# A change to a kernel

A Trainium2 kernel in Tile. Each change is traced through the code before it is run; then its result is given, and at the end why.

## The inputs

From the reference program:

~~~python
D_MODEL = 1024
BATCH = 1
SEQ = 1024
DEPTH = 2
DEC_BATCH = 8
DEC_SEQ = 1
PAST_LEN = 8192
PAGE_SIZE = 128
N_META = 16
N_MIXERS = 2
N_SSD_LAYERS = (DEPTH + 1) // 2
N_LRU_LAYERS = DEPTH // 2
CONV_WIDTH = 4
EPS = 1e-6
SSD_EXPAND = 2
D_INNER = SSD_EXPAND * D_MODEL
SSD_HEAD_DIM = 64
SSD_HEADS = D_INNER // SSD_HEAD_DIM
SSD_GROUPS = 8
SSD_HPG = SSD_HEADS // SSD_GROUPS
SSD_STATE = 128
SSD_CHUNK = 128
SSD_CONV_DIM = D_INNER + 2 * SSD_GROUPS * SSD_STATE
SSD_IN_DIM = D_INNER + SSD_CONV_DIM + SSD_HEADS
D_RNN = D_MODEL
LRU_BLOCKS = 8
LRU_BLOCK_W = D_RNN // LRU_BLOCKS
LRU_C = 8.0
D_FF = 4 * D_MODEL
kernel_name = "hybrid_ssd_rglru_decode_step"
~~~

The reference program's inputs, by name, type and shape:

~~~text
x_prompt: float32 [1, 1024, 1024]
x_sample: float32 [8, 1, 1024]
state_ssd_conv: float32 [1, 8, 3, 4096]
state_ssd_h: float32 [1, 8, 32, 64, 128]
state_lru_conv: float32 [1, 8, 3, 1024]
state_lru_h: float32 [1, 8, 1024]
meta_tokens: float32 [16, 1024]
norm_mix_pre: float32 [2, 1024]
norm_mix_post: float32 [2, 1024]
norm_ffn_pre: float32 [2, 1024]
norm_ffn_post: float32 [2, 1024]
ssd_w_in: float32 [1, 1024, 6176]
ssd_conv_w: float32 [1, 4, 4096]
ssd_conv_b: float32 [1, 4096]
ssd_dt_bias: float32 [1, 32]
ssd_a_log: float32 [1, 32]
ssd_d: float32 [1, 32]
ssd_norm: float32 [1, 2048]
ssd_w_out: float32 [1, 2048, 1024]
lru_w_in: float32 [1, 1024, 2048]
lru_b_in: float32 [1, 2048]
lru_conv_w: float32 [1, 4, 1024]
lru_conv_b: float32 [1, 1024]
lru_w_a: float32 [1, 8, 128, 128]
lru_b_a: float32 [1, 1024]
lru_w_x: float32 [1, 8, 128, 128]
lru_b_x: float32 [1, 1024]
lru_lambda: float32 [1, 1024]
lru_w_out: float32 [1, 1024, 1024]
lru_b_out: float32 [1, 1024]
ffn_w1: float32 [2, 1024, 4096]
ffn_w2: float32 [2, 4096, 1024]
~~~

## The kernel

This version passes the check below. Parts that the changes do not touch are left out, as marked.

~~~python
from contextlib import ExitStack
import numpy as np
import concourse.bass as bass
import concourse.tile as tile
from concourse import mybir
from concourse._compat import with_exitstack
from concourse.masks import make_identity
F32 = mybir.dt.float32
F16 = mybir.dt.float16
I32 = mybir.dt.int32
AF = mybir.ActivationFunctionType
OP = mybir.AluOpType
AX = mybir.AxisListType
PSUM = bass.MemoryType.PSUM
DRAM = bass.MemoryType.DRAM
RED = bass.bass_isa.ReduceOp
EXPSET = "natural_log_exp_and_others"
P = 128
D = 1024
KT = 8
NB = 8
NMETA = 16
SEQ = 1024
# ... lines 24 to 29 stand in the diff
SW = 256
EXPMASK = 0x7F800000
# ... lines 32 to 36 left out
_o = 0
for _n, _w in SMALL:
# ... lines 39 to 44 stand in the diff
    def tile(self, shape, dt, name=None):
        n = 1
        for x in shape[1:]:
            n *= x
        for f in self.free:
            t, o = f
            if o + n <= t.shape[-1]:
                f[1] = o + n
                v = t[:shape[0], o:o + n]
                return v if len(shape) == 2 else v.rearrange("p (a b) -> p a b", a=shape[1])
        raise ValueError("no room")
# ... lines 56 to 83 left out
class Body:
# ... lines 85 to 97 left out
    def tab(self, *args, **kw):
        if self.last_tab is None or self.nc.scalar.hold:
            self.last_tab = self.nc.scalar.activation(*args, **kw)
        else:
            with self.tc.issue_after(self.last_tab.ins):
                self.last_tab = self.nc.scalar.activation(*args, **kw)
# ... lines 104 to 109 left out
    def setup(self):
# ... lines 111 to 113 left out
        self.upool = ctx.enter_context(tc.tile_pool(name="u", bufs=1))
        self.ws = ctx.enter_context(tc.tile_pool(name="ws", bufs=2))
        self.wh = ctx.enter_context(tc.tile_pool(name="wh", bufs=5))
        self.dram = ctx.enter_context(tc.tile_pool(name="dram", bufs=1, space=DRAM))
        self.psp = ctx.enter_context(tc.tile_pool(name="ps", bufs=1, space=PSUM))
        c = self.const
        self.table(EXPSET)
        sm = c.tile([P, NSMALL], F32, name="sm")
        nc.sync.dma_start(sm, self.a["small"])
        self.sm = sm
        self.v = {n: sm[:, o:o + w] for n, (o, w) in SOFF.items()}
        self.ident = c.tile([P, P], F32, name="ident")
# ... lines 126 to 150 left out
                                    sg[:, i:i + 1], None, op0=OP.mult)
        self.ngs = c.tile([P, 16], F32, name="ngs")
# ... lines 153 to 163 stand in the diff
        sp += x(0) + [(a["w_dt"], "a", 32)]
        for g in range(G - 1):
            sp += x(g + 1) + z(g)
        sp += z(G - 1) + [(a["w_ssd_out"][s], "a") for s in range(8)]
# ... lines 168 to 184 left out
    def mm(self):
        t = self.mmtags[self.mmi % len(self.mmtags)]
        self.mmi += 1
        return self.psp.tile([P, 512], F32, tag=t, name="mm")
# ... lines 189 to 197 left out
    def load_strip(self, src, cols=SW):
        st = self.ws.tile([P, KT * cols], F32, tag="ws", name="ws")
# ... lines 200 to 206 left out
        inv = ty.tile([P, 1], F32, tag="winv", name="winv", bufs=8)
# ... lines 208 to 221 left out
    def wconv(self, st, kind, cols=SW):
        nc, ty = self.nc, self.tiny
        w = self.wh.tile([P, 2, KT * cols], F16, tag="wh", name="wh") if kind != "g" else None
# ... lines 225 to 248 left out
        s, inv, gb = self.strip_scale(rm)
# ... lines 250 to 258 left out
        def load(src, kind, cols=SW):
# ... lines 260 to 294 left out
        self.nc.vector.tensor_tensor(t, inv, ainv, op=OP.mult)
        return t
    def bundle(self, ps, w, m, act, c, kts=range(KT), first=True, last=True):
        nc = self.nc
        n = 3 * len(kts)
        i = 0
        for k in kts:
            whi = w[:, 0, k, m * P:(m + 1) * P]
            wlo = w[:, 1, k, m * P:(m + 1) * P]
            ahi, alo = act(k, c)
            for l, r in ((whi, ahi), (whi, alo), (wlo, ahi)):
# ... lines 306 to 319 stand in the diff
        r = pool.tile([P, CW], F32, tag="rstd", name="rstd", bufs=2)[:, :w]
        self.tab(r, ps[:, :w], AF.Ln, bias=self.eps, scale=1.0 / n)
        self.tab(r, r, AF.Exp, scale=-0.5)
        return r
    def add_square(self, ss, x, first, pool):
        nc = self.nc
        if first:
            nc.scalar.activation(ss, x, AF.Square)
        else:
# ... lines 329 to 340 stand in the diff
                nc.vector.scalar_tensor_tensor(uf[:, k], x[kk], self.gps[:, 8 * i + kk:8 * i + kk + 1], r,
                                               op0=OP.mult, op1=OP.mult)
            nc.scalar.activation(hi[:, ks], uf, AF.Copy)
            nc.vector.tensor_tensor(lo[:, ks], uf, hi[:, ks], op=OP.subtract)
            yield
    def boundary(self, m, ss, xc, piece, ipost, xdst, ipre, U, pool):
        nc = self.nc
        c, lo, hi = piece
        n = hi - lo
        gp = self.v["gpost"][:, 8 * ipost:8 * ipost + 8]
        yield
        r = self.rstd(ss, D, pool, n)
# ... lines 353 to 359 stand in the diff
                    nc.gpsimd.tensor_tensor(m[:, k], m[:, k], r, op=OP.mult)
                    nc.gpsimd.tensor_tensor(xc[:, k], xc[:, k], m[:, k], op=OP.add)
                else:
                    nc.vector.scalar_tensor_tensor(m[:, k], m[:, k], gp[:, k:k + 1], r, op0=OP.mult, op1=OP.mult)
                    nc.vector.tensor_tensor(xc[:, k], xc[:, k], m[:, k], op=OP.add)
                if k % 2:
                    nc.sync.dma_start(dst[:, k - 1:k + 1], xc[:, k - 1:k + 1])
# ... lines 367 to 384 stand in the diff
        pool = self.bnd
# ... lines 386 to 394 stand in the diff
            if c == 2:
                self.ahead = 2
            if lo:
                xc = pool.tile([P, 4, CW], F32, tag="uf", name="xc").rearrange("p k c -> p (k c)")
                xc = xc[:, :KT * n].rearrange("p (k c) -> p k c", k=KT)
            else:
                xc = pool.tile([P, KT, CW], F32, tag="xc", name="xc")[:, :, :n]
            nc.sync.dma_start(xc, xsrc[c].rearrange("p (k c) -> p k c", k=KT)[:, :, lo:hi])
            ss = pool.tile([P, CW], F32, tag="ss", name="ss", bufs=2)[:, :n]
            m = self.u_rows(U, c)[:, :, lo:hi]
            if pre is not None:
                pre(c, m)
            part = lambda k, c: tuple(z[:, lo:hi] for z in act(k, c))
            pss = {}
            if c == 0 and split0:
                for mm in range(KT):
                    pss[mm] = self.mm()
                    self.bundle(pss[mm][:, :n], ws[mm // 2][0], mm % 2, part, c, kts=range(split0), last=False)
                    self.tick()
            for mm in range(KT):
                w, inv = ws[mm // 2]
                if mm in pss:
                    ps = pss[mm]
                    self.bundle(ps[:, :n], w, mm % 2, part, c, kts=range(split0, KT), first=False)
                else:
                    ps = self.mm()
                    self.bundle(ps[:, :n], w, mm % 2, part, c)
                evac(piece, mm, ps[:, :n], inv, m[:, mm])
                self.add_square(ss, m[:, mm], mm == 0, pool)
                self.tick()
            self.lanes.append(self.boundary(m, ss, xc, piece, ipost, xdst[c], ipre, U, pool))
# ... lines 426 to 428 left out
    def first_phase(self, strips, act, evac):
        for cc in ((0, 1), (2,)):
# ... lines 431 to 434 left out
                self.drain()
            for s, w in enumerate(strips):
# ... lines 437 to 444 stand in the diff
        nc, tc = self.nc, self.tc
        a, v = self.a, self.v
# ... lines 447 to 454 stand in the diff
                self.rows, self.tmp = rows, tmp
                self.conv = {}
                self.zt = {}
                px = self.start(U)
                dtt = Carve([rows.tile([P, 2, T], F32, tag="yf", name="dtt", bufs=2)
                             .rearrange("p t c -> p (t c)") for _ in range(2)])
                dtp = self.dt_phase(U, dts, dtt, self.wneed())
# ... lines 462 to 464 left out
                for _ in px:
# ... lines 466 to 508 left out
        with tc.tile_pool(name="hb", bufs=1, reuse_waits="tile") as hb:
            self.half_b(hb)
        ysctx.close()
    def start_x(self, c):
        rows = self.rows
        room = None
        if c == 1:
            x = [rows.tile([P, E + 3], F32, tag="conv", name="xc", bufs=8)[:, :3 * CW] for _ in range(3)]
        else:
            nm, n = ("z", 1) if c else ("yf", 2)
            x = [rows.tile([P, 2, T], F32, tag=nm, name="xc", bufs=n).rearrange("p t c -> p (t c)")]
            if c:
                x.append(rows.tile([P, E + 3], F32, tag="pre", name="xc", bufs=2)[:, :2 * CW])
            else:
# ... lines 523 to 529 stand in the diff
            n = min(t.shape[1], KT - len(out))
# ... lines 531 to 542 stand in the diff
            else:
# ... lines 544 to 552 stand in the diff
                nc.vector.scalar_tensor_tensor(ufs[h][:, k], x[kk], self.gps[:, kk:kk + 1], r, op0=OP.mult, op1=OP.mult)
        yield
        for h in range(2):
            ks = slice(4 * h, 4 * h + 4)
            nc.scalar.activation(U[:, 0, ks, cs], ufs[h], AF.Copy)
        yield
        for h, eng in enumerate((nc.gpsimd if c == 0 else nc.vector, nc.vector)):
            ks = slice(4 * h, 4 * h + 4)
            eng.tensor_tensor(U[:, 1, ks, cs], ufs[h], U[:, 0, ks, cs], op=OP.subtract)
        yield
    def start(self, U):
        nc, rows, tmp, wl = self.nc, self.rows, self.tmp, self.wl
# ... lines 565 to 567 left out
        sq = [rows.tile([P, E + 3], F32, tag=t, name="sq", bufs=n) for t, n in (("conv", 8), ("pre", 2))]
        sq = [t[:, i * CW:(i + 1) * CW] for t in sq for i in range(3)]
        sq.append(tmp.tile([P, CW], F32, tag="gsq", name="sq", bufs=2))
        uf = tmp.tile([P, 2, 8, 128], F32, tag="h0", name="uf").rearrange("p t b n -> p (t b n)")[:, :4 * CW]
        ufs = [uf.rearrange("p (k c) -> p k c", k=4), room]
# ... lines 573 to 582 left out
    def dt_phase(self, U, dts, dtt, w):
        nc, v = self.nc, self.v
        w, inv, _ = w
        inv = self.undo(inv, self.ginv[:, 0:1])
        ps = self.mm()
# ... lines 588 to 612 left out
        cs = dts.tile([P, 9, 32], F32, name="cs")
# ... lines 614 to 641 left out
        for q, (src, nm) in enumerate(((dt[:8, 9], "dtfm"), (dec, "decfm"))):
            nc.tensor.transpose(fps[:32, 8 * q:8 * q + 8], src, self.ident[:8, :8])
            hb = dtt.tile([32, 16, 8], F32, name=f"hb{q}")
# ... lines 645 to 650 left out
        self.dt, self.cs, self.ncs, self.ecd, self.es, self.dtd = dt, cs, ncs, ecd, es, dtd
    def softplus(self, out, x, pool, n, parts=1):
# ... lines 653 to 655 left out
        self.tab(e, e, AF.Exp, scale=-1.0)
        w = n // parts
        ps = [tuple(t[:, i * w:(i + 1) * w] for t in (out, x, e, d, z)) for i in range(parts)]
        for _, _, e, d, z in ps:
            nc.vector.tensor_scalar(d, e, 2.0, None, op0=OP.add)
        for _, _, e, d, z in ps:
            nc.vector.reciprocal(d, d)
        for _, _, e, d, z in ps:
            nc.vector.tensor_tensor(e, e, d, op=OP.mult)
        for _, _, e, d, z in ps:
            nc.vector.tensor_tensor(z, e, e, op=OP.mult)
        yield
        for _, _, e, d, z in ps:
            nc.vector.tensor_scalar(d, z, 2.0 / 17, None, op0=OP.mult)
        for c in (15, 13, 11, 9, 7, 5, 3, 1):
            for _, _, e, d, z in ps:
                nc.vector.scalar_tensor_tensor(d, d, 2.0 / c, z if c > 1 else e, op0=OP.add, op1=OP.mult)
        for o, x, e, d, z in ps:
            nc.vector.scalar_tensor_tensor(o, x, 0.0, d, op0=OP.max, op1=OP.add)
    def evac_ext(self, pre, ps, c, inv, bias=0.0):
        nc = self.nc
        if c == 0:
            dst = pre[:, 0:32].rearrange("p (b s) -> p b s", s=4)[:, :, 3]
# ... lines 679 to 685 stand in the diff
        nc = self.nc
        nc.scalar.activation(out, pre[:, 3:3 + E], AF.Identity, scale=w4[:, 3:4], bias=b1)
        for k in range(3):
            nc.vector.scalar_tensor_tensor(out, pre[:, k:k + E], w4[:, k:k + 1], out, op0=OP.mult, op1=OP.add)
        nc.gpsimd.tensor_copy(cvo[:, 0:3], pre[:, 1072:1075])
        nc.gpsimd.tensor_copy(cvo[:, 3:27].rearrange("p (b s) -> p b s", s=3),
                              pre[:, 0:32].rearrange("p (b s) -> p b s", s=4)[:, :, 1:4])
    def new_pre(self, state, tag="pre", bufs=2):
        nc = self.nc
        pre = self.rows.tile([P, E + 3], F32, tag=tag, name="pre", bufs=bufs)
        nc.gpsimd.tensor_copy(pre[:, 0:32].rearrange("p (b s) -> p b s", s=4)[:, :, 0:3],
                              state.rearrange("p (b s) -> p b s", s=3))
        nc.gpsimd.memset(pre[:, 32:35], 0.0)
        return pre
    def proj_x(self, g, start=False):
        nc, v = self.nc, self.v
        if start:
            st = self.yspool.tile([P, 4 * T], F16, tag="ysp", name="cst0").bitcast(F32)[:, :96]
# ... lines 704 to 709 left out
        def tile(j, pre):
            out = self.rows.tile([P, E + 3], F32, tag="conv", name="conv", bufs=8)[:, :E]
            rows.append(out)
            ti = 4 * g + j
            self.conv_tile(pre, out, v["cw"][:, 4 * ti:4 * ti + 4], v["cb"][:, ti:ti + 1], cvo[:, j])
            if j == 3:
                nc.gpsimd.dma_start(self.a["ssd_conv_o"][g], cvo)
        def strip():
            w, inv, _ = self.wneed()
            return w, self.undo(inv, self.ginv[:, 0:1])
        if start:
            pres = [self.new_pre(st[:, j], "conv", 8) for j in range(4)]
            yield
            ws = []
            for c in range(3):
                for j in range(4):
                    if c == 0 and j % 2 == 0:
# ... lines 727 to 733 stand in the diff
                        self.tick()
                    yield
        else:
            for s in range(2):
                w, inv = strip()
                for m in range(2):
                    j = 2 * s + m
# ... lines 741 to 747 stand in the diff
                        self.tick()
                        yield
        self.conv[g] = rows
    def silu_x(self, g):
        for r in self.conv[g]:
            self.tab(r, r, AF.Silu)
    def silu_z(self, g):
        self.tab(self.zt[g], self.zt[g], AF.Silu)
    def proj_z(self, g):
        nc = self.nc
        z = self.rows.tile([P, 2, T], F32, tag="z", name="z", bufs=1)
        self.zt[g] = z
        w, inv, _ = self.wneed()
        inv = self.undo(inv, self.ginv[:, 0:1])
# ... lines 762 to 769 stand in the diff
        if g + 1 < G:
            yield from self.proj_x(g + 1)
            yield from self.proj_z(g)
        else:
            yield from self.proj_z(g)
            yield from self.half_a()
    def ssd_group(self, g):
        nc, v, psp, tmp = self.nc, self.v, self.psp, self.tmp
        x0, x1, Bf, Cf = self.conv.pop(g)
        xs = (x0, x1)
        yf = self.rows.tile([P, 2, T], F32, tag="yf", name="yf", bufs=2)
        self.yfs[g] = yf
        hs = slice(4 * g, 4 * g + 4)
        ident, tri = self.ident, self.tri
        S = {}
# ... lines 785 to 792 left out
        def pe_a(i, cb):
            Q, tt, es, _ = dims(i)
            tp = psp.tile([P, 512], F32, tag="tp", name="tp")
# ... lines 796 to 799 left out
        def spread(i):
            Q, tt, es, _ = dims(i)
            L = tmp.tile([P, 4, 128], F32, tag="L", name="L", bufs=2)
# ... lines 803 to 805 left out
        def ew_a(i, tp, cb):
            Q, tt, es, _ = dims(i)
            xdt = tmp.tile([P, 4, 64], F32, tag="xdt", name="xdt", bufs=2)
            xdd = tmp.tile([P, 4, 64], F32, tag="xdd", name="xdd", bufs=2)
            L = S.pop(("L", i))
# ... lines 811 to 824 left out
        def pe_b(i):
            Q, tt, es, _ = dims(i)
            xdt, xdd, L, Bt = S.pop(i)
# ... lines 828 to 835 left out
        def ew_b(i, st, yo):
            Q, tt, es, _ = dims(i)
            hn = tmp.tile([P, 4, 64], F32, tag="hst", name="hst", bufs=2)
            yt = tmp.tile([P, 256], F32, tag="yt", name="yt", bufs=2)
# ... lines 840 to 842 left out
            else:
                nc.gpsimd.tensor_tensor(hn, hst[0], self.ecd[:, tt, hs, None].to_broadcast([P, 4, 64]), op=OP.mult)
                nc.vector.tensor_tensor(fl(hn), fl(hn), st[:, :256], op=OP.add)
                nc.vector.tensor_tensor(yt.rearrange("p (h d) -> p h d", h=4),
                                        yo[:, :256].rearrange("p (h d) -> p h d", h=4),
                                        self.es[:, tt, hs, None].to_broadcast([P, 4, 64]), op=OP.mult)
                nc.vector.tensor_tensor(yt, yt, yo[:, 256:], op=OP.add)
            hst[0] = hn
            S["y", i] = yt
        def pe_c(i, cb):
            Q = dims(i)[0]
            yt = S.pop(("y", i))
            for t in range(2):
                nc.tensor.transpose(cb[:, 128 + 128 * t:128 + 128 * t + Q], yt[:Q, 128 * t:128 * t + 128],
                                    ident[:Q, :Q])
        def ew_c(i, cb):
            Q, tt, es, c0 = dims(i)
# ... lines 860 to 865 stand in the diff
            nc.gpsimd.tensor_tensor(hv, hv, dv[:, :, None].to_broadcast([P, 16, 128]), op=OP.mult)
            xd = tmp.tile([P, 2, 8], F32, tag="xds", name="xds")
            for t in range(2):
                nc.vector.tensor_tensor(xd[:, t], xs[t][:, 0:32:4], self.dtfm[:, 2 * g + t], op=OP.mult)
# ... lines 870 to 885 stand in the diff
                    nc.vector.scalar_tensor_tensor(Bb, h0[:, t, b], 1.0, Cb, op0=OP.mult, op1=OP.mult,
                                                   accum_out=ys[:, t, b:b + 1])
            if b2 == 3:
                nc.gpsimd.dma_start(self.a["ssd_h_s"][g], h0)
        def sample_c():
            for t in range(2):
                nc.vector.scalar_tensor_tensor(yf[:, t, 0:8], xs[t][:, 0:32:4],
                                               v["dsk"][:, 2 * g + t:2 * g + t + 1], S["ys"][:, t],
                                               op0=OP.mult, op1=OP.add)
        n = 9
        spread(0)
        for i in range(n + 2):
            if i + 1 < n:
# ... lines 899 to 906 stand in the diff
            if i < n:
# ... lines 908 to 911 left out
                ew_b(i - 1, *rb)
# ... lines 913 to 918 stand in the diff
            if i == 8:
                sample_c()
            yield
        nc.gpsimd.dma_start(self.a["ssd_h_p"][g], hst[0])
    def group_norm(self, g):
# ... lines 924 to 943 stand in the diff
            nc.scalar.activation(ysp[:, :, 0, cs], yf[:, :, cs], AF.Copy)
            nc.vector.tensor_tensor(ysp[:, :, 1, cs], yf[:, :, cs], ysp[:, :, 0, cs], op=OP.subtract)
        if g < G - 1:
# ... lines 947 to 968 stand in the diff
        nc = self.nc
# ... lines 970 to 981 stand in the diff
            ws.append((w, self.undo(inv, self.ginv[:, 4:5])))
        def pre(c, m):
# ... lines 984 to 990 stand in the diff
        ctx = ExitStack()
        fp = ctx.enter_context(tc.tile_pool(name=f"ffn{l}", bufs=1, reuse_waits="tile"))
        acc = fp.tile([P, 3, KT, CW], F32, tag="acc", name="acc")
        for b in range(4):
# ... lines 995 to 1006 stand in the diff
                s0 = 3
            for s in range(s0, 4):
                w = self.wneed()
# ... lines 1010 to 1017 stand in the diff
                for s in range(4):
                    w, inv, _ = self.wneed()
# ... lines 1020 to 1031 stand in the diff
                def evac2(piece, mm, ps, inv, o):
                    c, lo, hi = piece
                    nc.vector.scalar_tensor_tensor(o, ps, inv, acc[:, c, mm, lo:hi], op0=OP.mult, op1=OP.add)
                ws = [self.wneed()[:2] for _ in range(4)]
# ... lines 1036 to 1042 stand in the diff
    def lru(self):
        nc, tc, ty = self.nc, self.tc, self.tiny
        a, v = self.a, self.v
        sctx = ExitStack()
        sm = sctx.enter_context(tc.tile_pool(name="lsm", bufs=1, reuse_waits="tile"))
        lc = sm.tile([P, 8, 9], F32, name="lhout")
        cst = sm.tile([P, 8, 24], F32, name="lcst")
        nc.sync.dma_start(cst, a["lru_cst"])
        cvo = sm.tile([P, 8, 27], F32, name="lcvo")
        one = lambda n, w=1: sm.tile([P, w], F32, name=n)
        spn, ngl, a8, n8, mx = (one(n, 8) for n in ("spn", "ngl", "a8", "n8", "mx"))
        nc.vector.tensor_scalar(ngl, v["lam"], -1.0, None, op0=OP.mult)
        for _ in self.softplus(spn, ngl, sm, 8):
            pass
# ... lines 1057 to 1063 stand in the diff
        xr, pres = {}, {}
        def xr_evac(s, w, m, c, ps):
            j = 2 * s + m
            if j not in pres:
                pres[j] = self.new_pre(cst[:, j], "xr", 8) if s < 3 else self.new_pre(cst[:, j])
            self.evac_ext(pres[j], ps, c, w[1], v["lbin"][:, j:j + 1])
            if c == 2:
                out = lp.tile([P, E + 3], F32, tag="xr", name="xr", bufs=8)[:, :E]
                self.conv_tile(pres[j], out, v["lcw"][:, 4 * j:4 * j + 4], v["lcb"][:, j:j + 1], cvo[:, j])
                nc.vector.tensor_reduce(mx[:, j:j + 1], out, axis=AX.X, op=OP.max, apply_absolute_value=True)
                xr[j] = out
        def strip():
            w, inv, _ = self.wneed()
# ... lines 1077 to 1079 left out
        lq = pctx.enter_context(tc.tile_pool(name="lpair", bufs=1, reuse_waits="tile"))
        hdone = set()
        def pair_lane():
            gw = E // 4
            for p2 in range(4):
# ... lines 1085 to 1101 left out
                    th = lq.tile([P, E], F32, tag="rt", name="rt", bufs=2)
# ... lines 1103 to 1116 left out
                for j in js:
# ... lines 1118 to 1120 left out
                    nc.vector.tensor_tensor_scan(h[:, 32:], av[:, 32:], bt[:, 32:], 0.0, op0=OP.mult, op1=OP.add)
                    hs = h[:, 0:32:4]
                    nc.vector.tensor_tensor(hs, av[:, 0:32:4], v["lh0"][:, 8 * j:8 * j + 8], op=OP.mult)
                    nc.vector.tensor_tensor(hs, hs, bt[:, 0:32:4], op=OP.add)
# ... lines 1125 to 1127 left out
                hdone.add(p2)
        self.lanes.append(pair_lane())
        w = strip()
# ... lines 1131 to 1138 stand in the diff
        nc.vector.tensor_reduce(bx[:, 0:1], mx, axis=AX.X, op=OP.max)
        nc.vector.tensor_reduce(bx[:, 1:2], v["lh0"], axis=AX.X, op=OP.max, apply_absolute_value=True)
# ... lines 1141 to 1143 left out
        nc.vector.scalar_tensor_tensor(hb, gx[:, 0:1], 32.3, gx[:, 1:2], op0=OP.mult, op1=OP.add)
        nc.vector.tensor_scalar(yb, gx[:, 2:3], self.gbound[:, 2:3], 32.0, op0=OP.mult, op1=OP.mult)
        nc.vector.tensor_tensor(yb, yb, gx[:, 3:4], op=OP.add)
        nc.vector.tensor_tensor(yb, yb, hb, op=OP.mult)
        nc.vector.tensor_scalar(yb, yb, 1.01, None, op0=OP.mult)
        sy, py = self.pow2(yb, 1, sm, "y")
        yinv = one("yinv")
        nc.vector.tensor_scalar(yinv, py, 2.0 ** -14, None, op0=OP.mult)
        def y_lane(p2):
# ... lines 1153 to 1155 left out
            for j in js:
                gt = Y[:, j].bitcast(F32).rearrange("p s c -> p (s c)")
                self.tab(gt, gt, AF.Gelu_apprx_tanh)
            yield
# ... lines 1160 to 1169 stand in the diff
        for s in range(4):
            w = strip()
            for m in range(2):
                j = 2 * s + m
# ... lines 1174 to 1181 stand in the diff
        self.drain()
        nc.gpsimd.dma_start(a["lru_h_o"], lc)
        pctx.close()
# ... lines 1185 to 1191 stand in the diff
        for s in range(4):
            w, inv, _ = self.wneed()
            ws.append((w, self.undo(inv, yinv)))
        self.last_phase(ws, yact, 2, self.xd[1], self.xd[2], 3, evac2, split0=6)
# ... lines 1196 to 1204 left out
def _strips(w, ns):
    k, n = w.shape
    return np.ascontiguousarray(w.reshape(k // P, P, ns, n // ns).transpose(2, 1, 0, 3).reshape(ns, P, -1))
def _fm(x):
    n = x.shape[-1] // P
    return np.moveaxis(x.reshape(x.shape[:-1] + (n, P)), (-1, -2), (0, 1))
# ... lines 1211 to 1218 stand in the diff
        idx += list(range(xo, xo + 256)) + list(range(bo, bo + 128)) + list(range(co, co + 128))
        idx += list(range(256 * g, 256 * g + 256))
# ... lines 1221 to 1224 left out
    for g in range(G):
# ... lines 1226 to 1228 left out
    o["w_ssd_out"] = np.concatenate([_strips(wo[:1024], 4), _strips(wo[1024:], 4)], 0)
    o["w_lru_in"] = np.concatenate([_strips(i["lru_w_in"][0][:, 1024:], 4), _strips(i["lru_w_in"][0][:, :1024], 4)], 0)
    o["w_lru_out"] = _strips(i["lru_w_out"][0], 4)
    o["w_ab"] = np.ascontiguousarray(np.stack([i["lru_w_a"][0].transpose(1, 0, 2), i["lru_w_x"][0].transpose(1, 0, 2)], 2))
# ... lines 1233 to 1238 left out
    h0 = i["state_ssd_h"][0].reshape(NB, G, 2, P, P)
    o["ssd_h0"] = np.ascontiguousarray(h0.transpose(1, 3, 2, 0, 4))
    bc = lambda x: np.broadcast_to(x, (P, x.size))
    pre = [i["norm_mix_pre"][0], i["norm_ffn_pre"][0], i["norm_mix_pre"][1], i["norm_ffn_pre"][1]]
    post = [i["norm_mix_post"][0], i["norm_ffn_post"][0], i["norm_mix_post"][1], i["norm_ffn_post"][1]]
    lb = i["lru_b_in"][0]
    parts = dict(gpre=np.concatenate([_fm(x) for x in pre], 1), gpost=np.concatenate([_fm(x) for x in post], 1),
                 ng=_fm(i["ssd_norm"][0]), cw=_fm(i["ssd_conv_w"][0][:, cidx]), cb=_fm(i["ssd_conv_b"][0][cidx]),
                 dsk=_fm(np.repeat(i["ssd_d"][0], 64)), dtb=bc(i["ssd_dt_bias"][0]), alog=bc(i["ssd_a_log"][0]),
                 lcw=_fm(i["lru_conv_w"][0]), lcb=_fm(i["lru_conv_b"][0]),
                 lbin=_fm(np.concatenate([lb[1024:], lb[:1024]])), lba=_fm(i["lru_b_a"][0]), lbx=_fm(i["lru_b_x"][0]),
                 lam=_fm(i["lru_lambda"][0]), lbout=_fm(i["lru_b_out"][0]), lh0=_fm(i["state_lru_h"][0]),
                 hpair=(np.arange(P)[:, None] // 2 == np.arange(16)).astype(f),
# ... lines 1252 to 1262 stand in the diff
        s = c[:, :, 3:27].reshape(P, n, 8, 3).transpose(2, 3, 1, 0).reshape(8, 3, n * P)
        return p, s
    c = r["ssd_conv_o"]
    tiles = [c[g, :, j] for j in (0, 1) for g in range(G)]
    order = [c[g, :, j] for g in range(G) for j in (0, 1)] + [c[g, :, 2] for g in range(G)] + [c[g, :, 3] for g in range(G)]
    sp, ss = conv_out(np.stack(order, 1))
    lp, ls = conv_out(r["lru_conv_o"])
    hp = r["ssd_h_p"].reshape(G, P, 4, 64).transpose(0, 2, 3, 1).reshape(1, 1, 32, 64, P)
    hs = r["ssd_h_s"].reshape(G, P, 2, 8, P).transpose(3, 0, 2, 1, 4).reshape(1, 8, 32, 64, P)
    lh = r["lru_h_o"].transpose(2, 1, 0).reshape(9, D)
    out = (y_p, y_s, sp[None, None], hp, lp[None, None], lh[None, 0:1], ss[None], hs, ls[None], lh[None, 1:9])
    return tuple(np.ascontiguousarray(x) for x in out)
# ... lines 1275 to 1288 left out
~~~

## The check

Each version is built for the chip and then run in the instruction-level simulator with its race detector on. The run must end, and the outputs must be finite and agree with the reference within bounds. A version can fail by a data race, a semaphore race, a deadlock, NaN or inf, wrong values, a read of memory that it has not written, or a refusal by the build. The simulator fills memory that was never written with NaN and refuses most reads of bytes that still belong to an earlier tile. Tile gives a tile its slot at its first write; tiles of one tag take their slots in the order in which the code first writes them, while other ready work may be reordered; a deadlock over slots is found when the kernel is built.

## Change 1, to the kernel above

~~~diff
--- before.py
+++ after.py
@@ -24,6 +24,8 @@
 NTOK = NMETA + SEQ
 T = 1050
 CW = 350
+NV = 1048
+WC = (350, 350, 348)
 E = 1072
 G = 8
 EPS = 1e-6
@@ -39,6 +41,8 @@
     SOFF[_n] = (_o, _w)
     _o += _w
 NSMALL = _o
+def cols(c):
+    return slice(c * CW, c * CW + WC[c])
 class Carve:
     def __init__(self, tiles):
         self.free = [[t, 0] for t in tiles]
@@ -153,11 +157,13 @@
         nc.vector.tensor_scalar(self.ngs, self.v["ng"], sg[:, 4:5], None, op0=OP.mult)
         self.gmx = c.tile([P, 4], F32, name="gmx")
         self.ngate = 0
-        self.xd = [self.dram.tile([3, P, KT * CW], F32, name=f"xd{i}") for i in range(3)]
-        self.yd = [self.dram.tile([P, 4 * T], F16, name=f"yd{i}") for i in range(G)]
+        self.xd = [[self.dram.tile([P, KT * w], F32, name=f"xd{i}{c}") for c, w in enumerate(WC)] for i in range(3)]
+        self.yd = [self.dram.tile([P, 4 * NV], F16, name=f"yd{i}") for i in range(G)]
         self.csd = self.dram.tile([288, P], F32, name="csd")
-        self.mad = self.dram.tile([3, P, KT * CW], F32, name="mad")
+        self.bcd = [self.dram.tile([8, 2, P], F32, name=f"bcd{i}") for i in range(2)]
+        self.mad = [self.dram.tile([P, KT * w], F32, name=f"mad{c}") for c, w in enumerate(WC)]
         a = self.a
+        self.xT = [a["x01"][0], a["x01"][1], a["x2"]]
         sp = []
         x = lambda g: [(a["w_ssd_in"][3 * g + s], "a" if g + s else "d") for s in range(2)]
         z = lambda g: [(a["w_ssd_in"][3 * g + 2], "a")]
@@ -306,14 +312,14 @@
                 nc.tensor.matmul(ps, l, r, start=first and i == 0, stop=last and i == n - 1)
                 i += 1
     def act_of(self, U):
-        return lambda k, c: (U[:, c, k, 0], U[:, c, k, 1])
+        return lambda k, c: (U[:, c, k, 0, :WC[c]], U[:, c, k, 1, :WC[c]])
     def new_u(self):
         U = self.upool.tile([P, 3, KT, 2, CW], F16, tag="u", name="U")
         self.uact = self.act_of(U)
         return U
     def u_rows(self, U, c):
         return U[:, c].bitcast(F32).rearrange("p k s c -> p k (s c)")
-    def rstd(self, sumsq, n, pool, w=CW):
+    def rstd(self, sumsq, n, pool, w):
         nc = self.nc
         ps = self.mm()
         nc.tensor.matmul(ps[:, :w], self.ones, sumsq, start=True, stop=True)
@@ -329,12 +335,13 @@
             t = pool.tile([P, CW], F32, tag="sqt", name="sqt", bufs=2)[:, :x.shape[-1]]
             nc.scalar.activation(t, x, AF.Square)
             nc.vector.tensor_tensor(ss, ss, t, op=OP.add)
-    def normed(self, x, ss, i, hi, lo, pool, tile=None):
-        nc = self.nc
-        r = self.rstd(ss, D, pool)
+    def normed(self, x, ss, i, hi, lo, pool):
+        nc = self.nc
+        n = hi.shape[-1]
+        r = self.rstd(ss, D, pool, n)
         yield
         for h in range(2):
-            uf = tile() if tile else pool.tile([P, 4, CW], F32, tag="uf", name="uf")
+            uf = pool.tile([P, 4, CW], F32, tag="uf", name="uf")[:, :, :n]
             ks = slice(4 * h, 4 * h + 4)
             for k in range(4):
                 kk = 4 * h + k
@@ -353,7 +360,7 @@
         yield
         if ipre is None:
             dst = xdst.rearrange("p (k c) -> p k c", k=KT)[:, :, lo:hi]
-            nv = KT if hi < CW else 6
+            nv = KT if hi < WC[c] else 6
             for k in range(KT):
                 if k >= nv:
                     nc.scalar.activation(m[:, k], m[:, k], AF.Copy, scale=gp[:, k:k + 1])
@@ -367,18 +374,18 @@
                 if k == 3:
                     yield
             return
-        ss2 = pool.tile([P, CW], F32, tag="ss", name="ss", bufs=2)
+        ss2 = pool.tile([P, CW], F32, tag="ss", name="ss", bufs=2)[:, :n]
         for k in range(KT):
             nc.vector.scalar_tensor_tensor(m[:, k], m[:, k], gp[:, k:k + 1], r, op0=OP.mult, op1=OP.mult)
             nc.vector.tensor_tensor(xc[:, k], xc[:, k], m[:, k], op=OP.add)
             self.add_square(ss2, xc[:, k], k == 0, pool)
             if k == 3:
                 yield
-        nc.gpsimd.dma_start(xdst, xc.rearrange("p k c -> p (k c)"))
-        yield
-        yield
-        yield
-        yield from self.normed([xc[:, k] for k in range(KT)], ss2, ipre, U[:, c, :, 0], U[:, c, :, 1], pool)
+        nc.gpsimd.dma_start(xdst.rearrange("p (k c) -> p k c", k=KT), xc)
+        yield
+        yield
+        yield
+        yield from self.normed([xc[:, k] for k in range(KT)], ss2, ipre, U[:, c, :, 0, :n], U[:, c, :, 1, :n], pool)
         self.udone.add(c)
     def last_phase(self, ws, act, ipost, xsrc, xdst, ipre, evac, pre=None, split0=None):
         nc = self.nc
@@ -386,9 +393,9 @@
         U = self.new_u()
         self.ahead = 1
         self.udone = set()
-        pieces = [(0, 0, CW), (1, 0, CW), (2, 0, CW)]
+        pieces = [(c, 0, WC[c]) for c in range(3)]
         if ipre is None:
-            pieces[2:] = [(2, 0, 224), (2, 224, CW)]
+            pieces[2:] = [(2, 0, 224), (2, 224, WC[2])]
         for piece in pieces:
             c, lo, hi = piece
             n = hi - lo
@@ -437,8 +444,8 @@
                 for m in range(2):
                     for c in cc:
                         ps = self.mm()
-                        self.bundle(ps[:, :CW], w[0], m, act, c)
-                        evac(s, w, m, c, ps[:, :CW])
+                        self.bundle(ps[:, :WC[c]], w[0], m, act, c)
+                        evac(s, w, m, c, ps[:, :WC[c]])
                         self.tick()
         self.bndctx.close()
     def ssd(self):
@@ -447,8 +454,8 @@
         alltags = self.mmtags = ["mm0", "mm1", "mm2", "tp", "mm3", "cb", "yo", "st"]
         ysctx = ExitStack()
         self.yspool = ysctx.enter_context(tc.tile_pool(name="yspool", bufs=1))
-        U = self.upool.tile([P, 2, KT, T], F16, tag="u", name="U")
-        self.uact = lambda k, c: (U[:, 0, k, c * CW:(c + 1) * CW], U[:, 1, k, c * CW:(c + 1) * CW])
+        U = self.upool.tile([P, 2, KT, NV], F16, tag="u", name="U")
+        self.uact = lambda k, c: (U[:, 0, k, cols(c)], U[:, 1, k, cols(c)])
         with tc.tile_pool(name="dts", bufs=1) as dts:
             with tc.tile_pool(name="rows", bufs=1, reuse_waits="tile") as rows, \
                     tc.tile_pool(name="tmp", bufs=1, reuse_waits="tile") as tmp:
@@ -523,7 +530,7 @@
                 t = rows.tile([P, 2, T], F32, tag=nm, name="xc", bufs=n).rearrange("p t c -> p (t c)")
                 x.append(t[:, :2 * CW])
                 room = t[:, 2 * CW:].rearrange("p (k c) -> p k c", c=CW)
-        src = self.a["xT"][c].rearrange("p (k c) -> p k c", k=KT)
+        src = self.xT[c].rearrange("p (k c) -> p k c", k=KT)
         out = []
         for t in x:
             t = t.rearrange("p (k c) -> p k c", c=CW)
@@ -531,12 +538,15 @@
             h = (n + 1) // 2 if c == 0 else n
             for o in range(0, n, h):
                 e = min(o + h, n)
-                self.nc.sync.dma_start(t[:, o:e], src[:, len(out) + o:len(out) + e])
-            out += [t[:, k] for k in range(n)]
+                self.nc.sync.dma_start(t[:, o:e, :WC[c]], src[:, len(out) + o:len(out) + e])
+            out += [t[:, k, :WC[c]] for k in range(n)]
         return out, room
     def start_norm(self, U, c, x, sq, ufs):
         nc, tmp = self.nc, self.tmp
-        ss = tmp.tile([P, 4, 128], F32, tag="L", name="ss", bufs=2).rearrange("p h d -> p (h d)")[:, :CW]
+        w = WC[c]
+        sq = [t[:, :w] for t in sq]
+        ufs = [t[:, :, :w] for t in ufs]
+        ss = tmp.tile([P, 4, 128], F32, tag="L", name="ss", bufs=2).rearrange("p h d -> p (h d)")[:, :w]
         for k in range(KT):
             if k == 0:
                 nc.scalar.activation(ss, x[0], AF.Square)
@@ -544,9 +554,9 @@
                 nc.scalar.activation(sq[k - 1], x[k], AF.Square)
                 (nc.gpsimd if c else nc.vector).tensor_tensor(ss, ss, sq[k - 1], op=OP.add)
         yield
-        r = self.rstd(ss, D, tmp)
-        yield
-        cs = slice(c * CW, (c + 1) * CW)
+        r = self.rstd(ss, D, tmp, w)
+        yield
+        cs = cols(c)
         for h in range(2):
             for k in range(4):
                 kk = 4 * h + k
@@ -679,7 +689,7 @@
             nc.scalar.activation(dst, ps[:, 0:8], AF.Identity, scale=inv, bias=bias)
             nc.scalar.activation(pre[:, 35:35 + 342], ps[:, 8:350], AF.Identity, scale=inv, bias=bias)
         else:
-            n = 350 if c == 1 else 348
+            n = WC[c]
             o = c * CW + 27
             nc.scalar.activation(pre[:, o:o + n], ps[:, :n], AF.Identity, scale=inv, bias=bias)
     def conv_tile(self, pre, out, w4, b1, cvo):
@@ -727,7 +737,7 @@
                         ws.append(strip())
                     w, inv = ws[j // 2]
                     ps = self.mm()
-                    self.bundle(ps[:, :CW], w, j % 2, self.uact, c)
+                    self.bundle(ps[:, :WC[c]], w, j % 2, self.uact, c)
                     self.evac_ext(pres[j], ps, c, inv)
                     if c == 2:
                         tile(j, pres[j])
@@ -741,7 +751,7 @@
                     pre = self.new_pre(st[:, j])
                     for c in range(3):
                         ps = self.mm()
-                        self.bundle(ps[:, :CW], w, m, self.uact, c)
+                        self.bundle(ps[:, :WC[c]], w, m, self.uact, c)
                         self.evac_ext(pre, ps, c, inv)
                         if c == 2:
                             tile(j, pre)
@@ -762,8 +772,8 @@
         for m in range(2):
             for c in range(3):
                 ps = self.mm()
-                self.bundle(ps[:, :CW], w, m, self.uact, c)
-                nc.scalar.activation(z[:, m, c * CW:(c + 1) * CW], ps[:, :CW], AF.Copy, scale=inv)
+                self.bundle(ps[:, :WC[c]], w, m, self.uact, c)
+                nc.scalar.activation(z[:, m, cols(c)], ps[:, :WC[c]], AF.Copy, scale=inv)
                 self.tick()
                 yield
     def fill(self, g):
@@ -860,6 +870,18 @@
             for t in range(2):
                 nc.vector.scalar_tensor_tensor(yf[:, t, c0:c0 + Q], xs[t][:, es], v["dsk"][:, 2 * g + t:2 * g + t + 1],
                                                cb[:, 128 + 128 * t:128 + 128 * t + Q], op0=OP.mult, op1=OP.add)
+        def sample_bc():
+            tp = self.mm()
+            for q, src in enumerate((Bf, Cf)):
+                nc.tensor.transpose(tp[:8, 128 * q:128 * q + 128], src[:, 0:32:4], ident)
+            row = tmp.tile([8, 2, 128], F32, tag="yt", name="row", bufs=2)
+            nc.scalar.activation(row.rearrange("p q n -> p (q n)"), tp[:8, :256], AF.Copy)
+            d = self.bcd[g % 2]
+            nc.sync.dma_start(d, row)
+            bc = self.wh.tile([P, 2, KT * SW], F16, tag="wh", name="bc").rearrange("p s c -> p (s c)").bitcast(F32)
+            bc = bc[:, :2048].rearrange("p (b q n) -> p b q n", b=8, q=2)
+            nc.sync.dma_start(bc, d[None].to_broadcast([P, 8, 2, 128]))
+            S["bc"] = bc
         def sample_a():
             hv = h0.rearrange("p t b n -> p (t b) n")
             dv = self.decfm[:, 2 * g:2 * g + 2].rearrange("p t b -> p (t b)")
@@ -870,16 +892,9 @@
             S["xd"] = xd
             S["ys"] = tmp.tile([P, 2, 8], F32, tag="ys", name="ys")
         def sample_b(b2):
-            xd, ys = S["xd"], S["ys"]
-            bp = self.mm()
-            for q, src in enumerate((Bf, Cf)):
-                for bb in range(2):
-                    o = 256 * q + 128 * bb
-                    nc.tensor.transpose(bp[:, o:o + 128], src[:, 8 * b2 + 4 * bb:8 * b2 + 4 * bb + 1].to_broadcast([P, P]),
-                                        ident)
-            for bb in range(2):
-                b = 2 * b2 + bb
-                Bb, Cb = bp[:, 128 * bb:128 * bb + 128], bp[:, 256 + 128 * bb:384 + 128 * bb]
+            xd, ys, bc = S["xd"], S["ys"], S["bc"]
+            for b in (2 * b2, 2 * b2 + 1):
+                Bb, Cb = bc[:, b, 0], bc[:, b, 1]
                 for t in range(2):
                     nc.vector.scalar_tensor_tensor(h0[:, t, b], Bb, xd[:, t, b:b + 1], h0[:, t, b], op0=OP.mult, op1=OP.add)
                 for t in range(2):
@@ -899,8 +914,6 @@
                 spread(i + 1)
             cb = psp.tile([P, 512], F32, tag="cb", name="cb")
             if 0 <= i - 2 < n:
-                if i == 2:
-                    nc.gpsimd.memset(yf[:, :, 1048:1050], 0.0)
                 pe_c(i - 2, cb)
             if 0 <= i - 1 < n:
                 rb = pe_b(i - 1)
@@ -913,6 +926,7 @@
             if i < n:
                 ew_a(i, ra, cb)
             if i == 1:
+                sample_bc()
                 sample_a()
             if i in (3, 4, 5, 6):
                 sample_b(i - 3)
@@ -924,20 +938,20 @@
         nc, tmp = self.nc, self.tmp
         z = self.zt.pop(g)
         yf = self.yfs.pop(g)
-        ysp = self.yspool.tile([P, 2, 2, T], F16, tag="ysp", name="ysp", bufs=1)
+        ysp = self.yspool.tile([P, 2, 2, NV], F16, tag="ysp", name="ysp", bufs=1)
         self.ysp = ysp
         sqs = []
         for c in range(3):
-            cs = slice(c * CW, (c + 1) * CW)
+            cs = cols(c)
             nc.vector.tensor_tensor(yf[:, :, cs], yf[:, :, cs], z[:, :, cs], op=OP.mult)
-            sq = [tmp.tile([P, CW], F32, tag="gsq", name="gsq", bufs=2) for _ in range(2)]
+            sq = [tmp.tile([P, CW], F32, tag="gsq", name="gsq", bufs=2)[:, :WC[c]] for _ in range(2)]
             for t in range(2):
                 nc.scalar.activation(sq[t], yf[:, t, cs], AF.Square)
             nc.gpsimd.tensor_tensor(sq[0], sq[0], sq[1], op=OP.add)
             yield
             yield
             yield
-            r = self.rstd(sq[0], 256, tmp)
+            r = self.rstd(sq[0], 256, tmp, WC[c])
             for t in range(2):
                 nc.vector.scalar_tensor_tensor(yf[:, t, cs], yf[:, t, cs], self.ngs[:, 2 * g + t:2 * g + t + 1], r,
                                                op0=OP.mult, op1=OP.mult)
@@ -947,22 +961,22 @@
             nc.gpsimd.dma_start(self.yd[g], ysp.rearrange("p t s c -> p (t s c)"))
     def half_a(self):
         nc = self.nc
-        yA = self.upool.tile([P, 4, 2, 2, T], F16, tag="u", name="yA")
+        yA = self.upool.tile([P, 4, 2, 2, NV], F16, tag="u", name="yA")
         for g in range(4):
             nc.sync.dma_start(yA[:, g].rearrange("p t s c -> p (t s c)"), self.yd[g])
-        act = lambda k, c: (yA[:, k // 2, k % 2, 0, c * CW:(c + 1) * CW], yA[:, k // 2, k % 2, 1, c * CW:(c + 1) * CW])
+        act = lambda k, c: (yA[:, k // 2, k % 2, 0, cols(c)], yA[:, k // 2, k % 2, 1, cols(c)])
         for s in range(4):
             w, inv, _ = self.wneed()
             inv = self.undo(inv, self.ginv[:, 4:5])
             for m in range(2):
                 for c in range(3):
                     ps = self.mm()
-                    self.bundle(ps[:, :CW], w, m, act, c)
+                    self.bundle(ps[:, :WC[c]], w, m, act, c)
                     ev = self.tmp.tile([P, 4, 128], F32, tag="L", name="ev", bufs=2)
-                    ev = ev.rearrange("p h d -> p (h d)")[:, :CW]
-                    nc.scalar.activation(ev, ps[:, :CW], AF.Copy, scale=inv)
+                    ev = ev.rearrange("p h d -> p (h d)")[:, :WC[c]]
+                    nc.scalar.activation(ev, ps[:, :WC[c]], AF.Copy, scale=inv)
                     mm = 2 * s + m
-                    nc.gpsimd.dma_start(self.mad[c, :, mm * CW:(mm + 1) * CW], ev)
+                    nc.gpsimd.dma_start(self.mad[c][:, mm * WC[c]:(mm + 1) * WC[c]], ev)
                     self.tick()
                     yield
     def half_b(self, hb):
@@ -970,12 +984,12 @@
         yrow = {}
         for k in range(8, 14):
             g, t = divmod(k, 2)
-            r = hb.tile([P, 2, T], F16, tag="yB", name="yB", bufs=6)
+            r = hb.tile([P, 2, NV], F16, tag="yB", name="yB", bufs=6)
             nc.sync.dma_start(r, self.yd[g].rearrange("p (t s c) -> p t s c", t=2, s=2)[:, t])
             yrow[k - 8] = (r[:, 0], r[:, 1])
         for t in range(2):
             yrow[6 + t] = (self.ysp[:, t, 0], self.ysp[:, t, 1])
-        act = lambda k, c: tuple(z[:, c * CW:(c + 1) * CW] for z in yrow[k])
+        act = lambda k, c: tuple(z[:, cols(c)] for z in yrow[k])
         ws = []
         for s in range(4):
             w, inv, _ = self.wneed()
@@ -984,7 +998,7 @@
             nc.sync.dma_start(m, self.mad[c].rearrange("p (k c) -> p k c", k=KT))
         def evac(piece, mm, ps, inv, o):
             nc.vector.scalar_tensor_tensor(o, ps, inv, o, op0=OP.mult, op1=OP.add)
-        self.last_phase(ws, act, 0, self.a["xT"], self.xd[0], 1, evac, pre)
+        self.last_phase(ws, act, 0, self.xT, self.xd[0], 1, evac, pre)
     def ffn(self, l):
         nc, tc, ty = self.nc, self.tc, self.tiny
         act = self.uact
@@ -995,12 +1009,12 @@
             H = fp.tile([P, 3, KT, 2, CW], F16, tag="H", name="H")
             def evac(s, w, m, c, ps):
                 k = 2 * s + m
-                r = fp.tile([P, CW], F32, tag="r", name="r", bufs=2)
+                r = fp.tile([P, CW], F32, tag="r", name="r", bufs=2)[:, :WC[c]]
                 nc.scalar.activation(r, ps, AF.Relu, scale=w[2])
-                h = fp.tile([P, CW], F32, tag="h", name="h", bufs=2)
+                h = fp.tile([P, CW], F32, tag="h", name="h", bufs=2)[:, :WC[c]]
                 nc.vector.tensor_tensor(h, r, r, op=OP.mult)
-                nc.scalar.activation(H[:, c, k, 0], r, AF.Square)
-                nc.vector.tensor_tensor(H[:, c, k, 1], h, H[:, c, k, 0], op=OP.subtract)
+                nc.scalar.activation(H[:, c, k, 0, :WC[c]], r, AF.Square)
+                nc.vector.tensor_tensor(H[:, c, k, 1, :WC[c]], h, H[:, c, k, 0, :WC[c]], op=OP.subtract)
             s0 = 0
             if b == 0:
                 self.first_phase([self.wneed() for _ in range(3)], act, evac)
@@ -1010,8 +1024,8 @@
                 for m in range(2):
                     for c in range(3):
                         ps = self.mm()
-                        self.bundle(ps[:, :CW], w[0], m, act, c)
-                        evac(s, w, m, c, ps[:, :CW])
+                        self.bundle(ps[:, :WC[c]], w[0], m, act, c)
+                        evac(s, w, m, c, ps[:, :WC[c]])
                         self.tick()
             hact = self.act_of(H)
             if b < 3:
@@ -1020,12 +1034,12 @@
                     for m in range(2):
                         for c in range(3):
                             ps = self.mm()
-                            self.bundle(ps[:, :CW], w, m, hact, c)
-                            o = acc[:, c, 2 * s + m]
+                            self.bundle(ps[:, :WC[c]], w, m, hact, c)
+                            o = acc[:, c, 2 * s + m, :WC[c]]
                             if b == 0:
-                                nc.scalar.activation(o, ps[:, :CW], AF.Copy, scale=inv)
+                                nc.scalar.activation(o, ps[:, :WC[c]], AF.Copy, scale=inv)
                             else:
-                                nc.vector.scalar_tensor_tensor(o, ps[:, :CW], inv, o, op0=OP.mult, op1=OP.add)
+                                nc.vector.scalar_tensor_tensor(o, ps[:, :WC[c]], inv, o, op0=OP.mult, op1=OP.add)
                             self.tick()
             else:
                 self.open_bnd()
@@ -1036,7 +1050,7 @@
                 if l == 0:
                     self.last_phase(ws, hact, 1, self.xd[0], self.xd[1], 2, evac2)
                 else:
-                    self.last_phase(ws, hact, 3, self.xd[2], self.a["yT"], None, evac2)
+                    self.last_phase(ws, hact, 3, self.xd[2], [self.a["y01"][0], self.a["y01"][1], self.a["y2"]], None, evac2)
                     self.drain()
                     self.bndctx.close()
         ctx.close()
@@ -1057,7 +1071,7 @@
         nc.vector.tensor_scalar(a8, spn, 8.0, None, op0=OP.mult)
         nc.vector.tensor_scalar(n8, spn, -8.0, None, op0=OP.mult)
         act = self.uact
-        Y = sm.tile([P, KT, 2, T], F16, name="Y")
+        Y = sm.tile([P, KT, 2, NV], F16, name="Y")
         xctx = ExitStack()
         lp = xctx.enter_context(tc.tile_pool(name="lrow", bufs=1, reuse_waits="tile"))
         self.rows = lp
@@ -1131,8 +1145,8 @@
         for m in range(2):
             for c in range(3):
                 ps = self.mm()
-                self.bundle(ps[:, :CW], w[0], m, act, c)
-                xr_evac(3, w, m, c, ps[:, :CW])
+                self.bundle(ps[:, :WC[c]], w[0], m, act, c)
+                xr_evac(3, w, m, c, ps[:, :WC[c]])
                 self.tick()
         nc.gpsimd.dma_start(a["lru_conv_o"], cvo)
         bx, gx, hb, yb = one("bx", 4), one("gx", 4), one("hbd"), one("yb")
@@ -1160,10 +1174,9 @@
             for j in js:
                 h = xr[j]
                 gt = Y[:, j].bitcast(F32).rearrange("p s c -> p (s c)")
-                y = lq.tile([P, T], F32, tag="rt", name="y", bufs=2)
+                y = lq.tile([P, NV], F32, tag="rt", name="y", bufs=2)
                 nc.vector.scalar_tensor_tensor(y[:, 0:8], h[:, 0:32:4], sy, gt[:, 0:8], op0=OP.mult, op1=OP.mult)
-                nc.vector.scalar_tensor_tensor(y[:, 8:1048], h[:, 32:], sy, gt[:, 8:1048], op0=OP.mult, op1=OP.mult)
-                nc.gpsimd.memset(y[:, 1048:1050], 0.0)
+                nc.vector.scalar_tensor_tensor(y[:, 8:], h[:, 32:], sy, gt[:, 8:], op0=OP.mult, op1=OP.mult)
                 nc.scalar.activation(Y[:, j, 0], y, AF.Copy)
                 nc.vector.tensor_tensor(Y[:, j, 1], y, Y[:, j, 0], op=OP.subtract)
                 yield
@@ -1174,8 +1187,8 @@
                 gt = Y[:, j].bitcast(F32).rearrange("p s c -> p (s c)")
                 for c in range(3):
                     ps = self.mm()
-                    self.bundle(ps[:, :CW], w[0], m, act, c)
-                    nc.scalar.activation(gt[:, c * CW:(c + 1) * CW], ps[:, :CW], AF.Identity, scale=w[1],
+                    self.bundle(ps[:, :WC[c]], w[0], m, act, c)
+                    nc.scalar.activation(gt[:, cols(c)], ps[:, :WC[c]], AF.Identity, scale=w[1],
                                          bias=v["lbin"][:, 8 + j:9 + j])
                     self.tick()
             self.lanes.append(y_lane(s))
@@ -1185,7 +1198,7 @@
         xctx.close()
         self.table(EXPSET)
         self.open_bnd()
-        yact = lambda k, c: (Y[:, k, 0, c * CW:(c + 1) * CW], Y[:, k, 1, c * CW:(c + 1) * CW])
+        yact = lambda k, c: (Y[:, k, 0, cols(c)], Y[:, k, 1, cols(c)])
         def evac2(piece, mm, ps, inv, o):
             nc.scalar.activation(o, ps, AF.Identity, scale=inv, bias=v["lbout"][:, mm:mm + 1])
         ws = []
@@ -1211,8 +1224,10 @@
 def _layout(i):
     f = np.float32
     o = {}
-    xt = np.concatenate([i["x_sample"][:, 0], i["meta_tokens"], i["x_prompt"][0], np.zeros((2, D), f)], 0)
-    o["xT"] = np.ascontiguousarray(xt.reshape(3, CW, KT, P).transpose(0, 3, 2, 1)).reshape(3, P, KT * CW)
+    xt = np.concatenate([i["x_sample"][:, 0], i["meta_tokens"], i["x_prompt"][0]], 0)
+    xt = xt.reshape(NV, KT, P).transpose(2, 1, 0)
+    xs = [np.ascontiguousarray(xt[:, :, cols(c)]).reshape(P, KT * WC[c]) for c in range(3)]
+    o["x01"], o["x2"] = np.stack(xs[:2], 0), xs[2]
     idx = []
     for g in range(G):
         xo, bo, co = 2048 + 256 * g, 4096 + 128 * g, 5120 + 128 * g
@@ -1252,11 +1267,12 @@
                  hpar=(np.arange(P)[:, None] % 2 == np.arange(P) // 64).astype(f))
     o["small"] = np.ascontiguousarray(np.concatenate([parts[n].reshape(P, w) for n, w in SMALL], 1))
     return o
-OUTS = dict(yT=(3, P, KT * CW), ssd_conv_o=(G, P, 4, 27), ssd_h_p=(G, P, 4, 64), ssd_h_s=(G, P, 2, 8, P),
+OUTS = dict(y01=(2, P, KT * CW), y2=(P, KT * WC[2]), ssd_conv_o=(G, P, 4, 27), ssd_h_p=(G, P, 4, 64), ssd_h_s=(G, P, 2, 8, P),
             lru_conv_o=(P, 8, 27), lru_h_o=(P, 8, 9))
 def _unlayout(r):
-    y = r["yT"].reshape(3, P, KT, CW).transpose(0, 3, 2, 1).reshape(T, D)
-    y_s, y_p = y[0:8].reshape(NB, 1, D), y[24:1048].reshape(1, SEQ, D)
+    y = [t.reshape(P, KT, -1).transpose(2, 1, 0).reshape(-1, D) for t in (r["y01"][0], r["y01"][1], r["y2"])]
+    y = np.concatenate(y, 0)
+    y_s, y_p = y[0:8].reshape(NB, 1, D), y[24:].reshape(1, SEQ, D)
     def conv_out(c):
         n = c.shape[1]
         p = c[:, :, 0:3].transpose(2, 1, 0).reshape(3, n * P)
~~~

### Trace

1. Hunks in diff order.
- Constants `NV = 1048`, `WC = (350, 350, 348)`, and `cols(c)` giving 0:350, 350:700, 700:1048.
- `setup`: `xd` and `mad` become per-chunk DRAM tiles; `yd` is 4·NV wide; new `bcd` (two DRAM tiles [8,2,128]); `self.xT` is a list of inputs.
- `act_of`, `rstd`, `normed`: width `WC[c]`; the default `w` and the `tile` parameter are dropped.
- `boundary`, `last_phase`, `first_phase`: `ss2`, U writes, pieces and PSUM widths are sliced; the `xdst` DMA becomes 3-D.
- `ssd`, `start_x`, `start_norm`: U is NV wide; loads and scratch are sliced.
- `evac_ext`, `proj_x`, `proj_z`: widths.
- New `sample_bc`: one `mm` bank, `row` on tag "yt", a `bcd` round trip, `bc` on tag "wh". `sample_b` reads `bc` instead of PSUM. The `yf` memset goes.
- `group_norm`, `half_a`, `half_b`, `ffn`, `lru`: widths; the `y` memset goes.
- Host layout: `x01`, `x2`, `y01`, `y2`.

2. Do the removed memsets leave an unwritten column that is read? `yf` stays T wide, and `group_norm` now reads it through `cs = cols(c)`, ending at 1047. `z` is written at `z[:, m, cols(c)]`, so columns 1048 and 1049 of each row are no longer written. In `lru`, `y` is NV wide: `y[:, 0:8]` and `y[:, 8:]` (1040 columns, matching `h[:, 32:]` = 1072 − 32) cover it. `Y[:, j]` holds 2·1048 fp16 = 1048 fp32, all written through `gt[:, cols(c)]` before the Gelu. `y` is closed; `z` is not.

3. Who else reads `z`? The unchanged line is `self.tab(self.zt[g], self.zt[g], AF.Silu)`, and `self.zt[g] = z` is the whole tile `[P, 2, T]`, T = 1050, tag "z", `bufs=1`. Before the change the three evacuations wrote `c * CW:(c + 1) * CW`, up to column 1049. Now, for m = 0 and 1: c = 0 writes 0:350, c = 1 writes 350:700, c = 2 writes 700:1048. Per partition the tile is 8400 bytes; bytes 4192–4199 (row 0) and 8392–8399 (row 1) get no write under this tile. The diff has no hunk at `silu_z` and adds no memset of `z`.

4. What do those bytes hold at g = 0? In `start_x`, `nm, n = ("z", 1) if c else ("yf", 2)` puts an earlier tile `xc` in the same single slot for c = 2. Viewed as six rows of 350, it is loaded at `t[:, o:e, :WC[c]]`, columns 0:348. Flat elements 1048–1049 are row 2, columns 348–349; elements 2098–2099 are row 5, columns 348–349. The new load skips exactly these, so the bytes were never written by that tile either, or hold still older contents of reused SBUF. Either way the tile `z` has not written them, and the Silu reads them. The call site of `silu_z` lies in the lines left out; `group_norm` multiplies `yf` by `z` with no other activation printed, so the gate depends on it. The read of unwritten bytes occurs in group 0, on every schedule. For g ≥ 1 the same bytes belong to the previous `z` tile. Any NaN from the Silu stays in columns 1048–1049, which `cols(c)` excludes downstream, so the outputs would not carry it.

5. `start_x` and `start_norm`. For c = 2 the source is `x2`, [P, 8·348], viewed [P, 8, 348]; destination rows are sliced to 348 and `out` returns the same slices. `sq`, `ufs`, `ss` and `r` are cut to `w`, and `U[:, 0, ks, cs]` is 348 wide. Shapes agree and no pad column is read.

6. `dt_phase` reads the NV-wide U in lines left out; its token slices cannot be checked. Real tokens end at 1047, which is inside U. The other callers of `rstd` and `normed`, if any, are also unprinted; the four printed `rstd` calls pass a width.

7. `boundary` aliasing for c = 2. `m = self.u_rows(U, c)[:, :, lo:hi]` occupies bytes 0–1391 of each 1400-byte k row. The hi write `U[:, c, :, 0, :n]` covers bytes 0–695 and the lo write bytes 700–1395. `act_of` reads the same two ranges, and `m` is last read before `normed`. `pre` loads `mad[2]` as [P, 8, 348] into `m`; `half_a` wrote it at `mm * 348:(mm + 1) * 348` for mm = 0..7, total 2784. `xd[i][2]` is written with the `k=KT` view and read back with it. Final pieces are (2, 0, 224) and (2, 224, 348): n = 124, 8·124 = 992 ≤ 1400 in the "uf" tile, and `hi < WC[c]` picks 6 for the last piece. Consistent.

8. `ffn`: `H`, `acc`, `r`, `h` are written at `:WC[c]`, and read through `act_of(H)` and `acc[:, c, mm, lo:hi]` with hi ≤ 348 for c = 2. Every read is inside a write.

9. `sample_bc` operands. `src[:, 0:32:4]` is [128, 8] fp32; its transpose lands in `tp[:8, 0:128]` and `tp[:8, 128:256]`, and the ScalarE copy reads `tp[:8, :256]`, all written. Sample b sits at column 4b, equal to the old `8 * b2 + 4 * bb`. The DMA source `row` is SBUF, which suits the Trainium skill's "PSUM — Partial Sum Buffer", where DMA has no route to PSUM. `d` is written whole, then read with a zero partition step; the Trainium skill's "DMA: Bandwidth & Descriptors" allows a source to repeat. That page also warns that one queue does not order two DMAs; the order comes from Tile's dependency on the tile `d`, and `bcd[g % 2]` is rewritten two groups later under the same tracking. `bc` is 2·2048 fp16 = 2048 fp32, filled entirely. `Bb` is now overwritten in SBUF as scratch, after both `h0` updates for that b have read it; values match.

10. Slot pressure. `row` on "yt" (`bufs=2`, 1024 bytes as `yt`): at i = 1 `ew_b(0)` writes `yt` 0, then `row` takes the second slot; at i = 2 `pe_c(0)` frees the first before `ew_b(1)`, and `row` frees after its DMA. No cycle. `bc` holds one of five "wh" slots from i = 1 to i = 6, and its readers need only `xd`, `h0`, `ys`. Whether prefetched strips fill all five slots at i = 1 depends on `wneed` and `ahead`, left out; in group 7 `half_a` runs alongside. A slot deadlock at build remains possible but is not shown by the printed lines.

11. Host layout: 8 + 16 + 1024 = 1048 rows; `y[24:]` has 1024 rows. The kernel's argument binding is left out.

12. Weighing. The width changes, `sample_bc` and the layout close on printed lines. The "wh" deadlock would come first but is only possible. The fault certain on every schedule is the in-place Silu over the full 1050-wide `z`, two columns per row of which `proj_z` no longer writes, in a reused slot. The forecast is a refused read of memory the tile has not written, at the first `silu_z`; a NaN report is the runner-up, and a pass would need the simulator to tolerate that read.

Verdict before the run: it reads memory that it has not written, or goes out of bounds (chance of passing: 10 in 100).

### Result

The version read memory that it had not written, or went out of bounds.

~~~text
RuntimeError: Attempt to read data for sbuf tensor z_1852 (id: 199) accessed memory that's partially uninitialized
~~~

## Trying a fix

Steps 3 and 4 found this: `z_1852` is the tile of `proj_z`, and "partially uninitialized" fits columns 1048 and 1049 of each row, read by `silu_z`. Allocating `z` with `NV` columns makes the tile exactly what `cols(c)` writes; a memset would restore removed padding.

~~~diff
--- before.py
+++ after.py
@@ -766,5 +766,5 @@
     def proj_z(self, g):
         nc = self.nc
-        z = self.rows.tile([P, 2, T], F32, tag="z", name="z", bufs=1)
+        z = self.rows.tile([P, 2, NV], F32, tag="z", name="z", bufs=1)
         self.zt[g] = z
         w, inv, _ = self.wneed()
~~~

The six evacuations cover 0:350, 350:700 and 700:1048 of both rows, so the whole-tile Silu reads only written elements, and `group_norm` stays inside them. The slot keeps the larger size of `xc`, so space does not grow. No other printed read crosses column 1047. What remains is a later fault hidden by this one, such as a left-out reader in `dt_phase` or the `bc` path; a pass is the likelier outcome. Chance of passing: 85 in 100.

The patched version passed the check.

The run confirms that the width of `z` was the only fault this check met; the patched version was not run on a chip. The patch cures the fault, adds no order and gives up no part of the change.

The forecast's "No other printed read crosses column 1047" is too wide: `h[:, 32:]` in `lru` ends at column 1071, but `conv_tile` writes all of `out`.

## Why change 1 failed

The deciding rule is the checker's, as the message shows it: a read such as this Silu's that includes uninitialized bytes is refused. Before the change `z[:, m, c * CW:(c + 1) * CW]` reached column 1049, so the whole-tile Silu met only written elements.

Going by the printed code, only the checker objects (not run on a chip): the Silu is elementwise and in place, so stale values stay in two pad columns that `cols(c)` excludes.

The trace in hindsight. Step 3 decided it by setting the full-width Silu against the narrowed evacuation; bytes 4192–4199 and 8392–8399 recount correctly.

Step 4 rested on the unprinted call site of `silu_z`, which the result bears out; "group 0" stays likely, since the message names no group. Steps 6, 10 and 11 left doubts on unprinted lines. The failing version built and ran up to this read, so the "wh" slot deadlock of step 10 did not arise. The patched version changes only the width of `z` and keeps `sample_bc`, so its pass settles `dt_phase`, the callers of `rstd` and the argument binding for the simulator. The refused read also came before any NaN report.

To carry over. When a change narrows the writes to a tile but leaves its allocated width, list every reader of that tile, including unchanged lines that pass it whole and unsliced, and compare each read range with the new write range.
